# A change to a kernel

A Trainium2 kernel in raw Bass. Each change is traced through the code before it is run; then its result is given, and at the end why.

## The inputs

From the reference program:

~~~python
D_MODEL = 1024
BATCH = 1
SEQ = 256
DEPTH = 2
GRID_W = 64
CTX_LEN = 256
HEAD_DIM = 64
ATTN_SCALE = HEAD_DIM ** -0.5
BLOCK = 128
N_MIX_HEADS = D_MODEL // HEAD_DIM
A_HEADS = N_MIX_HEADS // 2
A_KV_HEADS = A_HEADS // 4
A_WINDOW = 128
B_HEADS = N_MIX_HEADS - A_HEADS
NA_KH_MAX = 8
NA_KW = 16
NA_QCOLS = 16
NA_KCOLS = 32
C_HEADS = D_MODEL // (2 * HEAD_DIM)
C_VDIM = 2 * HEAD_DIM
ROPE_THETA = 10000.0
ROPE_AXIS_DIM = HEAD_DIM // 2
FF_DIM = 256 * math.ceil(8 * D_MODEL / (3 * 256))
N_EXPERTS = 8
TOP_K = 2
EXPERT_FF = 7 * D_MODEL // 2
LN_EPS = 1e-5
N_EVEN = (DEPTH + 1) // 2
N_ODD = DEPTH // 2
DN_ALPHA = (2 * DEPTH) ** 0.25
DN_BETA = (8 * DEPTH) ** -0.25
MASK_VALUE = -1e30
A_Q = A_HEADS * HEAD_DIM
A_KV = A_KV_HEADS * HEAD_DIM
B_W = B_HEADS * HEAD_DIM
AB_SPLITS = [A_Q, A_Q + A_KV, A_Q + 2 * A_KV, A_Q + 2 * A_KV + B_W, A_Q + 2 * A_KV + 2 * B_W]
AB_IN = A_Q + 2 * A_KV + 3 * B_W
AB_OUT = A_Q + B_W
C_QK = C_HEADS * 2 * HEAD_DIM
~~~

The reference program's inputs, by name, type and shape:

~~~text
x: float32 [1, 256, 1024]
c: float32 [1, 1024]
ctx: float32 [1, 256, 1024]
c_ctx: float32 [1024]
w_mod: float32 [2, 1024, 6144]
b_mod: float32 [2, 6144]
ln_g: float32 [2, 2, 1024]
ln_b: float32 [2, 2, 1024]
w_in_ab: float32 [1, 1024, 2304]
w_out_ab: float32 [1, 1024, 1024]
sink_a: float32 [1, 8]
rpb_b: float32 [1, 8, 15, 31]
w_in_c: float32 [1, 1024, 3072]
w_out_c: float32 [1, 1024, 1024]
lam_c: float32 [1, 4, 64]
subln_c: float32 [1, 128]
w_ffn_up: float32 [1, 1024, 5632]
w_ffn_down: float32 [1, 2816, 1024]
w_router: float32 [1, 1024, 8]
w_exp_up: float32 [1, 8, 1024, 7168]
w_exp_down: float32 [1, 8, 3584, 1024]
~~~

## The kernel

This version passes the check below. Parts that the changes do not touch are left out, as marked.

~~~python
import math
from contextlib import ExitStack
import numpy as np
import concourse.bass as bass
from concourse import mybir
F32 = mybir.dt.float32
F32R = mybir.dt.float32r
U32 = mybir.dt.uint32
I32 = mybir.dt.int32
ALU = mybir.AluOpType
ACT = mybir.ActivationFunctionType
AX = mybir.AxisListType
P = 128
D = 1024
KT = D // P
SEQ = 256
CTX = 256
# ... lines 18 to 31 left out
FT = FF // P
DU = 1 + (FT - 2) // 4
# ... lines 34 to 40 left out
LAM_INIT = 0.8 - 0.6 * math.exp(-0.3)
# ... lines 42 to 49 stand in the diff
DR = 2 * ROWS - 1
# ... lines 51 to 57 stand in the diff
PARTS = SEQ // LANE
# ... lines 59 to 66 left out
def shape_constants():
    cn = np.zeros((P, C_ALL), np.float32)
# ... lines 69 to 78 left out
    half = HD // 2
# ... lines 80 to 82 left out
    ang = np.concatenate([ar, ar, ac, ac], -1).astype(np.float32)
    ang = np.concatenate([ang, ang], -1).T
    cn[:, C_COS:C_COS + SEQ] = np.cos(ang)
# ... lines 86 to 91 stand in the diff
    cm[:, M_TRI:M_TRI + P] = np.triu(np.ones((P, P), np.float32), 1)
    cm[:, M_IOTA:M_I32] = np.arange(M_I32 - M_IOTA, dtype=np.float32)
    cm[:, M_I32:M_I32 + P] = np.arange(P) % LANE
    cm[:, M_ONE:M_ONE + P] = 1.0
    cm[:, M_SUM:M_SUM + LANE] = np.tile(np.eye(LANE, dtype=np.float32), (P // LANE, 1))
# ... lines 97 to 114 left out
def trunk(nc, x, ctx_in, vecs, consts, item_consts, w_mod, ln_g, ln_b, w_in_ab, w_out_ab, sink_a, rpb, w_in_c,
          w_out_c, lam_c, subln, w_up, w_down, w_router, w_eup, w_edown, out):
    ctx = ExitStack()
    with ctx:
        base = 16512
        def sb(name, shape, dt, off):
            return nc.alloc_sbuf_tensor_at(name, shape, dt, offset=base + off)
        def sem(name):
            return ctx.enter_context(nc.semaphore(name))
        K = 1024
        X = sb("X", [P, BLK, D], F32, 0)
        HH = sb("HH", [P, KT, TOK], F32R, 16 * K)
        HL = sb("HL", [P, KT, TOK], F32R, 32 * K)
        ROWS_AT = sb("ROWS_AT", [P, KT, TOK], F32, 32 * K)
        RAW = sb("RAW", [P, RING, CW], F32, 48 * K)
        WH = sb("WH", [P, 2, CW], F32R, 80 * K)
        WL = sb("WL", [P, 2, CW], F32R, 96 * K)
        CN = sb("CN", [P, C_ALL], F32, 112 * K)
# ... lines 133 to 135 left out
        VT = sb("VT", [P, 160], F32, o); o += 640
        ST = sb("ST", [P, KT, LANE], F32, o); o += 1024
        MODC = sb("MODC", [P, DEPTH, 48, 2], F32, o); o += 768
# ... lines 139 to 141 left out
        SM = sb("SM", [P, 384], F32, o); o += 1536
        IDX = sb("IDX", [P, 2, 8], U32, o); o += 64
        R0 = 125 * K
# ... lines 145 to 152 left out
        V1 = sb("V1", [P, BLK, D], F32, R0 + 32 * K)
# ... lines 154 to 159 stand in the diff
        OSBX = sb("OSBX", [P, D], F32, R0 + 52 * K)
# ... lines 161 to 238 left out
        BACKR = sb("BACKR", [P, NS, 2 * P], F32R, 112 * K + 512)
# ... lines 240 to 256 left out
        CM = sb("CM", [P, CM_ALL], F32, R0 + 60 * K)
# ... lines 258 to 272 left out
        ACC = [sb(f"ACC{i}", [P, 512], F32, at) for i, at in enumerate((108 * K, 110 * K, R0 + 82624, o))]
# ... lines 274 to 308 left out
        PS = ctx.enter_context(nc.psum_tensor("PS", [P, 8, 512], F32))
        fbias = nc.dram_tensor("bias_rows", [B_HEADS * DR, GRID_W, ZL], F32, kind="Internal").ap()
        ident = CN[:, C_ID:C_ID + P]
# ... lines 312 to 340 stand in the diff
                move_chunk(w_out_ab[0], nh * 512, kh)
        C_UP = len(chunks)
# ... lines 343 to 345 left out
        C_DN = len(chunks)
# ... lines 347 to 350 left out
        C_IN1 = len(chunks)
# ... lines 352 to 357 left out
        C_OUT1 = len(chunks)
        for nh in range(2):
            for kh in range(2):
                move_chunk(w_out_c[0], nh * 512, kh)
# ... lines 362 to 375 stand in the diff
        early = [("weight", 0), ("weight", 1)]
        pos = {key: i for i, key in enumerate(key for key in loads if key not in early)}
        def raw(kind, c):
            if (kind, c) in early:
                return RAWF[:, c, :]
            return RAW[:, pos[kind, c] % RING, :]
        def landed(kind, c):
            if (kind, c) in early:
                return s_early[c], 16
            return s_landed[pos[kind, c] % RING], 16 * (pos[kind, c] // RING + 1)
# ... lines 386 to 398 left out
        s_stz = sem("silu_c_pad_zeroed")
# ... lines 400 to 410 stand in the diff
        s_zero = sem("zero_tile_ready")
# ... lines 412 to 422 left out
        s_sc = sem("scores_in_psum")
# ... lines 424 to 461 left out
        s_prod = sem("up_product_in_psum")
# ... lines 463 to 525 left out
        s_lame = sem("lambda_exp_done")
# ... lines 527 to 533 stand in the diff
        def n_keys(l, b):
            return CTX if l == 0 and b < 2 else TOK
# ... lines 536 to 542 stand in the diff
            return ((0, 1), (6, 7))[q][half]
# ... lines 544 to 585 left out
        PROD, QW = 7, CW // 2
        NPROD = PROD * (FT // 2 - 1)
# ... lines 588 to 614 left out
        def place(c):
            return c % 2 if c < C_DN else (c + 1) % 2
# ... lines 617 to 816 left out
        def _(gp):
# ... lines 818 to 858 left out
            for part in (0, 1, 3):
                gp.memset(ACC[part][:, :], 0.0).then_inc(s_ini, 1)
# ... lines 861 to 863 left out
        def _(pe):
            mm = nc.tensor.matmul
# ... lines 866 to 874 left out
            nc.tensor.transpose(PS[:, 7, 112:160], VRN[:, :], CN[0:48, C_ID:C_ID + 48]).then_inc(s_vt, 1)
            def mod_columns(u):
                pe.wait_ge(s_modrow, u + 1)
                bank, at = column_place(u)
                for h in range(2):
                    last = nc.tensor.transpose(PS[:, bank, at + h * P:at + (h + 1) * P], mod_row(u)[:, h, :], ident)
                last.then_inc(s_modcol, 1)
# ... lines 882 to 888 stand in the diff
                for k in range(2):
                    for j in range(4):
# ... lines 891 to 896 stand in the diff
                    if dt >= 6:
# ... lines 898 to 902 left out
            def first_half(t, w, j, ks):
                for k in ks:
                    if t == 0:
                        pe.wait_ge(s_hr, k + 1)
                    cols = slice(j * P, (j + 1) * P)
                    mm3(PS[:, tile_bank(0, t), :], kview("s", WH[:, w, :])[:, k, cols], kview("s", WL[:, w, :])[:, k, cols],
                        HH[:, k, :], HL[:, k, :], k == 0, False)
            pe.wait_ge(s_silu, 2)
            pe.wait_ge(s_stz, 1)
            turn_tokens(range(0, 4))
# ... lines 913 to 919 stand in the diff
            mod_chunk(MQ + 1)
            pe.wait_ge(s_modc, 1)
            turn_tokens(range(4, 6))
            first_half(1, 0, 1, range(0, 4))
# ... lines 924 to 930 stand in the diff
            first_half(3, 1, 1, range(0, 4))
# ... lines 932 to 950 left out
            def h_halves():
                for n, b in enumerate(ln_blocks(0)):
# ... lines 953 to 963 left out
                    for dt in range(KT):
                        bank, at = half_place(1, turn, dt)
# ... lines 966 to 968 left out
                            last.then_inc(s_hps, 1)
# ... lines 970 to 977 stand in the diff
                    last = nc.tensor.transpose(PS[:, bank, at + n * P:at + (n + 1) * P],
# ... lines 979 to 981 left out
            def turn_context(part):
# ... lines 983 to 987 left out
                for dt in range(4 * part, 4 * part + 4):
                    bank, at = half_place(2, 1, dt)
# ... lines 990 to 993 left out
            def early_pair(ps, h, w, q, toks):
# ... lines 995 to 997 left out
                for j in range(2):
                    cols = slice(j * P, (j + 1) * P)
# ... lines 1000 to 1019 left out
            def project(l):
# ... lines 1021 to 1044 left out
                for kind in plan:
# ... lines 1046 to 1064 left out
                    else:
                        toks = lat if (l == 1 and kind == "q") else every
                        for j in range(2):
# ... lines 1068 to 1073 stand in the diff
                        if t[0] + b - t0 >= PB:
                            pe.wait_ge(s_qdr, t[0] + b - PB + 1)
                    for kh in range(2):
                        w = split_ready(c)
                        for b in range(BLK):
                            for k in range(4):
                                tk = slice(b * P, (b + 1) * P)
                                last = mm3(PS[:, tile_bank(l, t[0] + b), :], HH[:, kh * 4 + k, tk], HL[:, kh * 4 + k, tk],
                                           kview("m", WH[:, w, :])[:, k, :], kview("m", WL[:, w, :])[:, k, :],
                                           kh == 0 and k == 0, kh == 1 and k == 3)
                            if kh == 1:
# ... lines 1085 to 1095 stand in the diff
                    nk = n_keys(0, b)
# ... lines 1097 to 1114 left out
                def weigh(i, b, g, pair):
# ... lines 1116 to 1119 left out
                    for kt in range(nk // P):
                        for h in range(2):
                            j = 2 * pair + h
                            last = mm(PS[h * HD:(h + 1) * HD, 4 + i % 2, pair * P:(pair + 1) * P],
                                      values(0, g, j)[:, kt, :], PT0[:, j, kt * P:(kt + 1) * P],
                                      start=(kt == 0), stop=(kt == nk // P - 1))
# ... lines 1126 to 1148 stand in the diff
                    turn(i, b, g, 3)
# ... lines 1150 to 1153 left out
            def attention1():
                pe.wait_ge(s_qdr, NT0 + NT1)
                pe.wait_ge(s_rope, N_ROPE // 2)
                def scores(i):
                    gi, (b, g) = NG0 + i, groups[1][i]
                    for j in range(4):
                        if i >= 1:
                            pe.wait_ge(s_exp, 4 * (gi - 1) + j + 1)
                        qt, half, kt = head_of(1, g, j)
                        hp = slice(half * HD, half * HD + HD)
                        mm(PS[:, S1_BANKS[j], :], QT[hp, qt, b * P:(b + 1) * P], KTT[hp, kt, :],
# ... lines 1165 to 1175 left out
                def weigh(i):
# ... lines 1177 to 1179 left out
                    pe.wait_ge(s_otr, NG0)
# ... lines 1181 to 1188 left out
                def turn_block(q):
                    pe.wait_ge(s_ob, q + 1)
                    pe.wait_ge(s_exp, 4 * (NG0 + NG1))
# ... lines 1192 to 1234 left out
            def ffn():
# ... lines 1236 to 1253 left out
                def product(st, m):
# ... lines 1255 to 1264 left out
                    pe.wait_ge(*quarter_ready(n, s_qlo, s_lo))
                    hi, lo = ((HH[:, 0:4, 0:CTX], HL[:, 0:4, 0:CTX]), (HH[:, 4:8, 0:CTX], HL[:, 4:8, 0:CTX]),
# ... lines 1267 to 1269 left out
                    for j in range(2):
                        cols = slice(j * P, (j + 1) * P)
# ... lines 1272 to 1274 left out
                    last.then_inc(s_prod, 1)
# ... lines 1276 to 1280 left out
                for i, (nh, u, nk, k0) in enumerate(units):
                    w = split_ready(c)
# ... lines 1283 to 1289 stand in the diff
                    for n, b in enumerate(ln_blocks(1)):
                        tk = slice(b * P, (b + 1) * P)
                        for k in range(nk):
                            last = mm3(PS[:, y_bank(1, nh, b), :], down_hi(i)[:, k, tk], down_lo(i)[:, k, tk],
                                       kview(kind, WH[:, w, :])[:, k, :], kview(kind, WL[:, w, :])[:, k, :],
# ... lines 1295 to 1302 stand in the diff
                        last.then_inc(s_dn, 1)
# ... lines 1304 to 1319 stand in the diff
                for k in (0, 4, 1, 5, 2, 6, 3, 7):
# ... lines 1321 to 1324 left out
                    lane = k % 4 * LANE
# ... lines 1326 to 1335 left out
                tri, one = CM[:, M_TRI:M_TRI + P], CM[:, M_ONE:M_ONE + P]
# ... lines 1337 to 1346 left out
                mm(PS[:, 2, 8:16], one, MASKS[:, 0, :], start=False, stop=True).then_inc(s_rk, 1)
                spin(1, 4)
                pe.wait_ge(s_pr, 1)
                mm(PS[0:NC, 3, 16:24], one[0:NC, 0:NC], CMPR, start=True, stop=True).then_inc(s_nd, 1)
# ... lines 1351 to 1681 left out
        def _(act):
            fn = nc.scalar.activation
            done = [0]
            def split(upto):
                for c in range(done[0], min(upto, C_MOE)):
                    act.wait_ge(*landed("weight", c))
                    if c >= 2:
                        act.wait_ge(*used[c - 2])
                    fn(WH[:, place(c), 0:width(c)], raw("weight", c)[:, 0:width(c)], ACT.Copy).then_inc(s_hi, 1)
                    done[0] = c + 1
            act.wait_ge(s_vtc, 1)
            for s in range(2):
                fn(ST[:, :, s], VT[:, 96 + 8 * s:104 + 8 * s], ACT.Silu).then_inc(s_silu, 1)
            def gate_out(p, s):
                for half in range(2):
                    act.wait_ge(s_gps, (0, 4, 8, 10)[p] + (2 * (1 - s if p == 0 else s) if p < 2 else 0) + half + 1)
                    dst = GATE3 if p == 3 else GATE[:, s, :]
                    fn(dst[:, half * 512:(half + 1) * 512], PS[:, gate_bank(p, s, half), :], ACT.Copy)\
# ... lines 1700 to 1706 stand in the diff
                for dt in dts:
                    act.wait_ge(s_hps, dt + 1)
                    fn(F[:, dt, :], PS[:, token_bank(dt), :], ACT.Copy).then_inc(s_xt, 1)
            def modulate_first(half):
                act.wait_ge(s_xt, 4 * half + 4)
                act.wait_ge(s_modc, half + 1)
                for dt in (4 * half + 2, 4 * half + 3):
                    for s, lo in ((1, 0), (0, CTX)):
# ... lines 1715 to 1731 stand in the diff
                        if h == 3 and s == 1:
# ... lines 1733 to 1743 left out
            def project(l):
                t = 0 if l == 0 else NT0
                for c, tiles in projection(l):
# ... lines 1747 to 1749 left out
                    for cols, dst in tiles:
                        act.wait_ge(s_qps, t + 1)
                        if isinstance(dst, str):
                            for kv in range(A_KV):
                                for half in range(2):
                                    last = fn(KTT[half * HD:(half + 1) * HD, kv, :],
                                              PS[kv * HD:(kv + 1) * HD, tile_bank(l, t), cols], ACT.Copy)
                            last.then_inc(s_qdr, 1)
# ... lines 1758 to 1763 stand in the diff
                gs = groups[0]
# ... lines 1765 to 1774 left out
                def block_hi(i):
                    b, g = gs[i]
# ... lines 1777 to 1782 stand in the diff
                for j in range(4):
                    exps(0, gs[0][0], j)
                for i, (b, g) in enumerate(gs):
# ... lines 1786 to 1790 left out
                    for j in range(4):
                        n = 4 * i + j
                        act.wait_ge(s_ptp, n + 1)
# ... lines 1794 to 1802 stand in the diff
                    block_hi(i)
            def attention1():
                def exps(i):
                    gi = NG0 + i
                    for j in range(4):
                        act.wait_ge(s_nm, NG0 + 4 * i + j + 1)
                        fn(S[:, gi % 2, j, :], PS[:, S1_BANKS[j], :], ACT.Exp, bias=NM(gi)[:, j:j + 1],
                           scale=-1.0, accum_out=SU(gi)[:, j:j + 1]).then_inc(s_exp, 1)
                def turned(i):
                    for j in range(2):
                        n = pts_before(NG0 + i) + j
                        act.wait_ge(s_ptp, n + 1)
                        fn(PT[:, n % 2, :], PS[:, 2 + n % 2, :], ACT.Copy).then_inc(s_ptc, 1)
                def squares(i):
                    q, g = i // 4, i % 4
                    act.wait_ge(s_osb, i + 1)
                    for h in range(2):
                        at = 2 * g + h
                        fn(TQ[:, :], osb1(q)[:, at * P:(at + 1) * P], ACT.Square,
                           accum_out=SS(q)[:, at:at + 1]).then_inc(s_sqa, 1)
# ... lines 1823 to 1947 left out
            for st in range(1, FT // 2):
# ... lines 1949 to 1951 left out
                act.wait_ge(s_prod, n + 1)
                act.wait_ge(s_mul, 2 * st)
                fn(COMB[:, :], PS[:, product_bank(n), :], ACT.Copy).then_inc(s_first, 1)
# ... lines 1955 to 1959 left out
                if st == FT // 2 - 1:
                    act.wait_ge(s_prod, n + 4)
# ... lines 1962 to 1970 left out
            for i in range(len(units)):
                if i == 0:
                    gate_out(1, 0)
                    gate_out(1, 1)
# ... lines 1975 to 1984 stand in the diff
            h_router()
            act.wait_ge(s_lp, 1)
            fn(LSUM[:, :], PS[:, 4, 0:SEQ], ACT.Copy).then_inc(s_ll, 1)
# ... lines 1988 to 1991 left out
            def gathered(i, half):
                act.wait_ge(s_gat, i * 2 + (half + 1))
                for dt in range(4 * half, 4 * half + 4):
                    at = dt % 4 * SMALLS
# ... lines 1996 to 2007 left out
            def out_hi(j, nh, i, end):
# ... lines 2009 to 2011 left out
                fn(YSH[:, j, :], PS[:, 4 + j, :], ACT.Identity, bias=SM[:, 373:374], scale=SLOTW(j)).then_inc(s_y, 1)
            def out_last_hi(j):
                act.wait_ge(s_yg, j + 1)
                fn(YSH[:, j, :], YG[:, j, :], ACT.Identity, bias=SM[:, 373:374], scale=SLOTW(j)).then_inc(s_yh, 1)
# ... lines 2016 to 2190 left out
        def _(dve):
# ... lines 2192 to 2196 left out
            def link(ins):
                ins.then_inc(chain_sem[0], 1)
                chain[0] += 1
                dve.wait_ge(chain_sem[0], term[0] + chain[0])
            def split(upto):
                for c in range(done[0], min(upto, C_MOE)):
                    dve.wait_ge(s_hi, c + 1)
                    n = width(c)
                    v.tensor_tensor(WL[:, place(c), 0:n], raw("weight", c)[:, 0:n], WH[:, place(c), 0:n].bitcast(F32),
                                    ALU.subtract).then_inc(s_lo, 1)
                    done[0] = c + 1
# ... lines 2208 to 2210 left out
            for l in range(DEPTH):
                for seg in (1, 4):
                    at = VT[:, l * 48 + seg * 8:l * 48 + seg * 8 + 8]
                    link(v.tensor_scalar(at, at, 1.0, None, ALU.add))
            def mod_columns(u):
                dve.wait_ge(s_modcol, u + 1)
                bank, at = column_place(u)
                ps = PS[:, bank, at:at + 256].rearrange("p (h j q) -> p h j q", h=2, j=4)[:, :, :, 0:2]
                if u < MOD_PRE:
                    cols = MODC[:, 0, 0:16, :].rearrange("p (h u j) s -> p h u j s", h=2, u=2)[:, :, u, :, :]
                    bias = VT[:, 0:16].rearrange("p (h u j) -> p h u j", h=2, u=2)[:, :, u, :]
                else:
                    l, seg = divmod(u, 6)
                    cols = MODC[:, l, seg * 8:seg * 8 + 8, :].rearrange("p (h j) s -> p h j s", h=2)
# ... lines 2225 to 2232 stand in the diff
                            last = v.tensor_scalar(F[:, dt, lo:lo + 256], F[:, dt, lo:lo + 256], MODC[:, 0, 8 + dt, s:s + 1],
                                                   MODC[:, 0, dt, s:s + 1], ALU.mult, ALU.add)
                        link(last)
                    else:
                        dve.wait_ge(s_hf, 4 * half + 2 * (j - 1))
# ... lines 2238 to 2249 stand in the diff
            first_split(1)
# ... lines 2251 to 2270 left out
            def h_split(h, turn, ks):
                    half, toks = half_tokens(h, turn)
                    for k in ks:
                        dve.wait_ge(s_hf, h_before[h] + turn * KT + k + 2)
                        link(v.tensor_copy(HH[:, k:k + 2, toks], F[:, k:k + 2, toks]))
                        v.tensor_tensor(HL[:, k:k + 2, toks], F[:, k:k + 2, toks],
                                        HH[:, k:k + 2, toks].bitcast(F32), ALU.subtract).then_inc(s_hr, 1)
# ... lines 2278 to 2302 left out
            def attention0():
# ... lines 2304 to 2354 left out
                def block_lo(i):
# ... lines 2356 to 2358 left out
                    v.tensor_tensor(HL[:, 2 * g:2 * g + 2, b * P:(b + 1) * P],
                                    PS[:, 4 + i % 2, 0:256].rearrange("p (j q) -> p j q", j=2),
                                    hd.bitcast(F32), ALU.subtract).then_inc(s_otr, 1)
# ... lines 2362 to 2365 left out
                for i, (b, g) in enumerate(gs):
# ... lines 2367 to 2378 stand in the diff
                def front(i, js=range(4)):
                    gi = NG0 + i
# ... lines 2381 to 2397 left out
                def back(i):
                    gi, g = NG0 + i, i % 4
                    dve.wait_ge(s_ops, 2 * NG0 + i + 1)
# ... lines 2401 to 2413 left out
                def block_lo(q):
                    b = 2 + q
                    for half in range(2):
                        dve.wait_ge(s_oth, NG0 + 2 * q + half + 1)
                        dst = slice(half * 4, half * 4 + 4)
                        v.scalar_tensor_tensor(HL[:, dst, b * P:(b + 1) * P],
# ... lines 2420 to 2425 stand in the diff
                for i in range(NG1):
# ... lines 2427 to 2445 left out
            def residual_block(p, nh, b, between=None):
# ... lines 2447 to 2449 left out
                if p == 1:
                    dve.wait_ge(s_dn, nh * (DU + 3) + DU + i)
# ... lines 2452 to 2523 left out
            def fold_router():
                g, b = (VT[:, 112 + 8 * (4 + r):120 + 8 * (4 + r)] for r in range(2))
                shift, scale = (MODC[:, 1, 8 * (3 + r):8 * (4 + r), 0] for r in range(2))
                link(v.tensor_tensor(MODF[:, 0, :], scale, b, ALU.mult))
                v.tensor_tensor(MODF[:, 0, :], MODF[:, 0, :], shift, ALU.add)
                v.tensor_tensor(MODF[:, 1, :], scale, g, ALU.mult).then_inc(s_modf, 1)
            def mixer(l):
                for i, (c, _) in enumerate(projection(l)):
# ... lines 2532 to 2534 left out
                    if i >= 1:
# ... lines 2536 to 2543 stand in the diff
                else:
# ... lines 2545 to 2558 left out
            def product_lo(i):
                nh, u, nk, k0 = units[i]
                dve.wait_ge(s_gh, i + 1)
                if i == 1:
                    dve.wait_ge(s_prod, NPROD - 1)
                v.tensor_tensor(down_lo(i)[:, 0:nk, :], GT[:, k0:k0 + nk, :], down_hi(i)[:, 0:nk, :].bitcast(F32),
                                ALU.subtract).then_inc(s_gl, 1)
# ... lines 2566 to 2571 left out
            def token_sum_lo(n, dst, x, hi):
                dve.wait_ge(s_shi, n + 1)
                v.tensor_tensor(dst, x, hi.bitcast(F32), ALU.subtract).then_inc(s_slo, 1)
# ... lines 2575 to 2670 left out
                weight_sum(st, 2)
# ... lines 2672 to 2689 stand in the diff
            v.memset(SM[:, 245:246], 0.0).then_inc(s_y, 6)
            v.memset(SM[:, 246:247], 0.0).then_inc(s_sused, SPI)
# ... lines 2692 to 2704 left out
            v.tensor_tensor(DIF, M8[:, :, 1], M8[:, :, 0], ALU.subtract).then_inc(s_gx, 1)
# ... lines 2706 to 2985 left out
def in_chunks(w, axes):
    w = w.transpose(axes)
    return np.ascontiguousarray(w).reshape(*w.shape[:-2], CW)
# ... lines 2989 to 2993 left out
def kernel(**inputs):
    import concourse.bacc as bacc
    from concourse.bass_utils import run_bass_kernel_spmd
    given = {k: np.ascontiguousarray(v) for k, v in inputs.items()}
# ... lines 2998 to 3001 left out
    given["w_mod"] = mod_chunks(given["w_mod"])
# ... lines 3003 to 3008 stand in the diff
    arrays, args = {}, []
    for name in INPUTS:
        a = given[name]
        arrays["in_" + name] = a
        args.append(nc.dram_tensor("in_" + name, a.shape, mybir.dt.from_np(a.dtype), kind="ExternalInput").ap())
    args.append(nc.dram_tensor("out_0", (1, SEQ, D), F32, kind="ExternalOutput").ap())
    trunk(nc, *args)
    return run_bass_kernel_spmd(nc, [arrays], core_ids=[0]).results[0]["out_0"]
~~~

## The check

Each version is built for the chip and then run in the instruction-level simulator with its race detector on. The run must end, and the outputs must be finite and agree with the reference within bounds. A version can fail by a data race, a semaphore race, a deadlock, NaN or inf, wrong values, a read of memory that it has not written, or a refusal by the build. The simulator fills memory that was never written with NaN and refuses most reads of bytes that still belong to an earlier tile.

## Change 1, to the kernel above

~~~diff
--- before.py
+++ after.py
@@ -42,8 +42,8 @@
 CW = 2048
 MOD_UNITS = 12
 MQ = 4
-MOD_PRE, MOD_ATT, MOD_DOWN = 2, 7, 2
-MOD_LAST = MOD_PRE + MOD_ATT + MOD_DOWN
+MOD_PRE, MOD_ATT0, MOD_ATT = 2, 4, 4
+SUMMED = (2, 3, 8, 9, 10, 11)
 LANE = 32
 RING = 4
 MRING = 8
@@ -51,7 +51,8 @@
 DC = 2 * NKW - 1
 ZL = 2 * GRID_W - 1
 C_ID, C_MA, C_MB, C_COS, C_SIN, C_IOTA = 0, 128, 640, 704, 960, 1216
-C_ALL = 1224
+C_ONE, LANES_ONE = 1224, 64
+C_ALL = C_ONE + LANES_ONE
 NS = 3
 BIG = 2 * P
 SMALLS = NS * LANE
@@ -86,6 +87,8 @@
     turned_sign = np.where(np.arange(P) // 16 % 2 == 0, -1.0, 1.0)[:, None].astype(np.float32)
     cn[:, C_SIN:C_SIN + SEQ] = np.sin(ang) * turned_sign
     cn[:, C_IOTA:C_IOTA + 8] = np.arange(8, dtype=np.float32)
+    for lane in range(2):
+        cn[:, C_ONE + lane * LANE + lane] = 1.0
     return cn
 def item_constants():
     cm = np.zeros((P, CM_ALL), np.float32)
@@ -154,6 +157,12 @@
         TQ = sb("TQ", [P, P], F32, R0 + 48 * K)
         S = sb("S", [P, 2, 4, 512], F32, R0 + 58 * K)
         SX = sb("SX", [P, 4, 512], F32, 80 * K)
+        SW = sb("SW", [P, 4, 512], F32, 96 * K)
+        MSUM0 = sb("MSUM0", [P, 2, D], F32, R0 + 66 * K)
+        MSUM1 = sb("MSUM1", [P, 2, D], F32, 32 * K)
+        MSUM2 = sb("MSUM2", [P, 2, D], F32, R0 + 60 * K)
+        ROWS0 = sb("ROWS0", [P, 2, 2, P], F32, R0 + 80 * K)
+        ROWS1 = sb("ROWS1", [P, 2, P], F32, R0 + 56 * K)
         PT = sb("PT", [P, 2, 512], F32, R0 + 74 * K)
         PT0 = sb("PT0", [P, 4, 512], F32, R0 + 74 * K)
         OSB = sb("OSB", [P, D], F32, R0 + 78 * K)
@@ -312,29 +321,38 @@
         def mod_row(u):
             if u < MOD_PRE:
                 return ROWS_PRE[:, u, 0:256].rearrange("p (h q) -> p h q", h=2)
+            if u < MOD_ATT0:
+                return ROWS0[:, u % 2, :, :]
+            if u >= 10:
+                return ROWS1[:, :, :]
             return ROWS_AT[:, 4 + u % 2 * 2:6 + u % 2 * 2, TOK - P:TOK]
         def mod_place(u):
             if u < MOD_PRE:
                 return 6 + u, 0
-            if u < MOD_PRE + MOD_ATT:
-                return 7, 0
-            return (u % 2, 0) if u < MOD_LAST else (4, 0)
+            return {8: 0, 9: 4}.get(u, 7), 0
         def column_place(u):
             if u < MOD_PRE:
                 return 2 + u, 0
-            if u < MOD_PRE + MOD_ATT:
-                return 6, 0
-            return (2 + u % 2, 0) if u < MOD_LAST else (6, 0)
+            return {8: 2}.get(u, 6), 0
+        def mod_sum(u, lane):
+            if u < MOD_ATT0:
+                return MSUM0[:, lane, :]
+            return (MSUM1 if u < 10 else MSUM2)[:, u % 2, :]
+        def mod_lanes(u):
+            return range(2 if u < MOD_ATT0 else 1)
+        def summed_at(part, step):
+            steps = {"in": {i: [4 * 2 + i - 1] for i in range(1, 9)},
+                     "down": {1: [32], 2: [33], 3: [34, 35], 4: [36, 37], 5: [38, 39]},
+                     "in1": {3: [40], 4: [41], 5: [42], 6: [43], 7: [44], 8: [45], 9: [46, 47]}}
+            return steps[part].get(step, [])
         chunks = []
         def stat_chunk(w, n0):
             chunks.append(("s", w[:, n0:n0 + 256].rearrange("(k p) n -> p k n", p=P)))
         def move_chunk(w, n0, kh):
             chunks.append(("m", w[kh * 512:(kh + 1) * 512, n0:n0 + 512].rearrange("(k p) n -> p k n", p=P)))
-        wi = w_in_ab[0]
-        for n0 in (0, 256, 512, 768, 1024, 1280, 1536):
-            stat_chunk(wi, n0)
-        move_chunk(wi, 1792, 0)
-        move_chunk(wi, 1792, 1)
+        for c in range(9):
+            k = 8 if c < 7 else 4
+            chunks.append(("s" if c < 7 else "m", w_in_ab[c].rearrange("p (k n) -> p k n", k=k)))
         C_OUT0 = len(chunks)
         for nh in range(2):
             for kh in range(2):
@@ -362,14 +380,17 @@
         C_MOE = len(chunks)
         loads = []
         m_next = 0
-        for part in (("mod", 0), ("mod", 1), ("mod", 2), ("weight", 0), ("mod", 3), ("weight", 1),
+        for part in (("mod", 0), ("mod", 1), ("mod", 2), ("mod", 3), ("weight", 0), ("weight", 1),
                      ("mod", 4), ("mod", 5), ("mod", 6), ("mod", 7)):
             loads.append(part)
             m_next += part[0] == "mod"
         for c in range(2, C_MOE):
             loads.append(("weight", c))
-            chunks_here = {C_OUT0: MQ * MOD_ATT, C_DN + DU + 4: 2, C_DN + DU + 5: 2}
-            for _ in range(chunks_here.get(c, 2 * (C_DN + 2 < c <= C_DN + 2 + 2 * MOD_DOWN))):
+            mods_here = len(summed_at("in", c - 1)) if 2 <= c <= C_OUT0 else 0
+            mods_here += MQ * MOD_ATT * (c == C_OUT0)
+            mods_here += len(summed_at("down", c - C_DN - 2)) if C_DN < c < C_IN1 else 0
+            mods_here += len(summed_at("in1", c - C_IN1 - 1)) if C_IN1 < c < C_OUT1 else 0
+            for _ in range(mods_here):
                 loads.append(("mod", m_next))
                 m_next += 1
         assert m_next == MOD_UNITS * MQ
@@ -400,11 +421,15 @@
         s_modused = sem("mod_chunk_used")
         s_hi = sem("weights_hi_ready")
         s_lo = sem("weights_lo_ready")
+        s_hihalf = sem("first_weights_half_hi_ready")
+        s_lohalf = sem("first_weights_half_lo_ready")
         s_khalf = sem("first_contraction_half_used")
         s_fold = sem("norm_rows_folded")
         s_vt = sem("vectors_transposed")
         s_vtc = sem("vectors_copied")
         s_silu = sem("silu_c_ready")
+        s_modsum = sem("mod_products_summed")
+        s_modred = sem("mod_sums_in_psum")
         s_modrow = sem("mod_row_copied")
         s_modcol = sem("mod_columns_in_psum")
         s_modc = sem("mod_columns_ready")
@@ -527,7 +552,7 @@
         s_dve = sem("vector_chain")
         groups = [[(b, g) for b in range(4) for g in range(4)], [(b, g) for b in (2, 3) for g in range(4)]]
         NG0 = len(groups[0])
-        assert 2 * MOD_ATT <= NG0 - 2 and MOD_LAST + 1 == MOD_UNITS
+        assert MQ * MOD_ATT - 3 <= NG0 - 3 and MOD_PRE + MOD_ATT + len(SUMMED) == MOD_UNITS
         g_base = [0, NG0]
         pt_base = [0, 4 * NG0]
         NPT = 4 * NG0 + 2 * len(groups[1])
@@ -536,7 +561,7 @@
         def pts_before(gi):
             return 4 * gi if gi <= NG0 else 4 * NG0 + 2 * (gi - NG0)
         def probs0(gi):
-            return SX[:, :, :] if gi % 3 == 2 else S[:, gi % 3, :, :]
+            return (S[:, 0, :, :], SW[:, :, :], SX[:, :, :])[gi % 3]
         S1_BANKS = (0, 1, 7, 6)
         NG1 = len(groups[1])
         def turn1_bank(q, half):
@@ -882,7 +907,7 @@
             def mod_chunk(m):
                 u, q = divmod(m, MQ)
                 bank, at = mod_place(u)
-                if q == 0 and MOD_PRE < u < MOD_PRE + MOD_ATT:
+                if q == 0 and u >= MOD_ATT0:
                     pe.wait_ge(s_modrow, u)
                 pe.wait_ge(*landed("mod", m))
                 w = raw("mod", m).rearrange("p (k j n) -> p k j n", k=2, j=4)
@@ -891,6 +916,17 @@
                         last = mm(PS[j * LANE:(j + 1) * LANE, bank, at:at + 256], ST[:, 2 * q + k, :], w[:, k, j, :],
                                   start=(q == 0 and k == 0), stop=(q == MQ - 1 and k == 1))
                 last.then_inc(s_modused, 1)
+            def mod_reduce(u):
+                bank, at = mod_place(u)
+                pe.wait_ge(s_modsum, SUMMED.index(u) + 1)
+                pe.wait_ge(s_modrow, u)
+                for lane in mod_lanes(u):
+                    one = CN[:, C_ONE + lane * LANE:C_ONE + (lane + 1) * LANE]
+                    for j in range(4):
+                        last = mm(PS[j * LANE:(j + 1) * LANE, bank, at:at + 256], one,
+                                  mod_sum(u, lane)[:, j * 256:(j + 1) * 256],
+                                  start=lane == 0, stop=lane == len(mod_lanes(u)) - 1)
+                last.then_inc(s_modred, 1)
             def turn_tokens(dts):
                 for dt in dts:
                     pe.wait_ge(s_x[dt // 4], 64)
@@ -913,7 +949,7 @@
             for m in range(MQ):
                 mod_chunk(m)
             mod_columns(0)
-            pe.wait_ge(s_lo, 1)
+            pe.wait_ge(s_lohalf, 1)
             first_half(0, 0, 0, range(0, 2))
             mod_chunk(MQ)
             first_half(0, 0, 0, range(2, 4))
@@ -924,7 +960,7 @@
             turn_tokens(range(6, KT))
             mod_chunk(MQ + 2)
             mod_chunk(MQ + 3)
-            pe.wait_ge(s_lo, 2)
+            pe.wait_ge(s_lohalf, 2)
             first_half(2, 1, 0, range(0, 4))
             pe.wait_ge(s_xt, KT)
             mod_columns(1)
@@ -970,8 +1006,8 @@
             def turn_latents(n):
                 if n == 0:
                     pe.wait_ge(s_yread, y_read[1] + 4)
-                    pe.wait_ge(s_modrow, MOD_UNITS)
-                    pe.wait_ge(s_modc, MOD_UNITS)
+                    pe.wait_ge(s_modrow, 10)
+                    pe.wait_ge(s_modc, 10)
                 pe.wait_ge(s_xh, ln_before[1] + n + 1)
                 for dt in range(KT):
                     bank, at = half_place(2, 0, dt)
@@ -1068,6 +1104,12 @@
                             tile(toks.stop - toks.start, standing(w, plain(j * P), toks))
                     if c in (C_IN1 + 1, C_IN1 + 2):
                         turn_context(c - C_IN1 - 1)
+                    if c == 4:
+                        mod_reduce(2)
+                    if c == 6:
+                        mod_columns(2)
+                    if c == C_IN1 + 7:
+                        mod_reduce(10)
                     c += 1
                 for nh in range(1 if l == 0 else 2):
                     for b in range(BLK):
@@ -1085,11 +1127,18 @@
                                 last.then_inc(s_qps, 1)
                         if kh == 0:
                             last.then_inc(s_khalf, 1)
+                        if c == C_IN1 + 9:
+                            mod_columns(10)
+                        if c == C_IN1 + 10:
+                            mod_reduce(11)
+                        if c == C_IN1 + 11:
+                            pe.wait_ge(s_modc, 11)
+                            mod_columns(11)
                         c += 1
                     t[0] += BLK
             def attention0():
                 gs = groups[0]
-                mod_chunk(MQ * MOD_PRE)
+                mod_reduce(3)
                 pe.wait_ge(s_qdr, NT0)
                 pe.wait_ge(s_rope, N_ROPE0 // 2)
                 def scores(gi, b, g, units):
@@ -1126,23 +1175,25 @@
                     last.then_inc(s_ops, 1)
                 for i in range(2):
                     scores(i, *gs[i], (0, 1))
-                    mod_chunk(MQ * MOD_PRE + 1 + i)
+                    mod_chunk(MQ * MOD_ATT0 + i)
                     scores(i, *gs[i], (2, 3))
                 for i, (b, g) in enumerate(gs):
                     if i + 2 < len(gs):
                         scores(i + 2, *gs[i + 2], (0, 1))
-                    if i % 2 == 1 and i < 2 * MOD_ATT:
-                        u = MOD_PRE + i // 2
+                    if i == 0:
+                        mod_columns(MOD_ATT0 - 1)
+                    if i % 4 == 1 and i < MQ * MOD_ATT - 2:
+                        u = MOD_ATT0 + i // 4
                         pe.wait_ge(s_modc, u)
                         mod_columns(u)
-                    if 1 <= i < 2 * MOD_ATT - 1:
-                        mod_chunk(MQ * MOD_PRE + 2 * i + 2)
+                    if i == 0:
+                        mod_chunk(MQ * MOD_ATT0 + 2)
                     turn(i, b, g, 0)
                     turn(i, b, g, 1)
-                    if i < 2 * MOD_ATT - 1:
-                        mod_chunk(MQ * MOD_PRE + 2 * i + 3)
-                    if i == 2 * MOD_ATT:
-                        pe.wait_ge(s_modc, MOD_PRE + MOD_ATT)
+                    if i < MQ * MOD_ATT - 3:
+                        mod_chunk(MQ * MOD_ATT0 + i + 3)
+                    if i == NG0 - 2:
+                        pe.wait_ge(s_modc, MOD_ATT0 + MOD_ATT)
                         pe.wait_ge(s_scd, 4 * NG0)
                         gates(0)
                     turn(i, b, g, 2)
@@ -1283,7 +1334,7 @@
                     pe.wait_ge(s_gl, i + 1)
                     if i == DU:
                         pe.wait_ge(s_gate, 8)
-                        pe.wait_ge(s_modc, MOD_LAST)
+                        pe.wait_ge(s_modc, 9)
                     kind = chunks[c][0]
                     if i == 0:
                         pe.wait_ge(s_comb, NPROD - 2)
@@ -1295,8 +1346,6 @@
                                        u == 0 and k == 0, u == DU - 1 and k == nk - 1)
                         if u == DU - 1:
                             last.then_inc(s_dn, 1)
-                        if i in (3, 5) and n == 1:
-                            mod_columns(MOD_PRE + MOD_ATT + i // 2 - 1)
                         if (nh, u) == (1, DU - 1) and n >= 2:
                             turn_latents(n - 2)
                     if u < DU - 1:
@@ -1304,16 +1353,16 @@
                     if i == 0:
                         pe.wait_ge(s_mul, FT)
                         gates(1)
-                    if 1 <= i <= 2 * MOD_DOWN:
+                    if i == 3:
                         pe.wait_ge(s_gate, 8)
-                        for n in range(2):
-                            mod_chunk(MQ * (MOD_PRE + MOD_ATT) + 2 * (i - 1) + n)
-                    if i in (DU + 2, DU + 3):
+                        mod_reduce(8)
+                    if i == 4:
+                        mod_columns(8)
+                    if i == DU + 2:
                         pe.wait_ge(s_yread, y_read[1] + 3)
-                        for n in range(2):
-                            mod_chunk(MQ * MOD_LAST + 2 * (i - DU - 2) + n)
-                    if i == DU + 4:
-                        mod_columns(MOD_LAST)
+                        mod_reduce(9)
+                    if i == DU + 3:
+                        mod_columns(9)
                     c += 1
             def router():
                 pe.wait_ge(s_wr, 16)
@@ -1700,7 +1749,10 @@
                         .then_inc(s_gate, 1)
             def mod_row_out(u):
                 bank, at = mod_place(u)
-                act.wait_ge(s_modused, MQ * u + MQ)
+                if u in SUMMED:
+                    act.wait_ge(s_modred, SUMMED.index(u) + 1)
+                else:
+                    act.wait_ge(s_modused, MQ * u + MQ)
                 fn(mod_row(u), PS[:, bank, at:at + 256].rearrange("p (h q) -> p h q", h=2), ACT.Copy)\
                     .then_inc(s_modrow, 1)
             def tokens_out(dts):
@@ -1715,17 +1767,24 @@
                         last = fn(F[:, dt, lo:lo + 256], F[:, dt, lo:lo + 256], ACT.Identity,
                                   bias=MODC[:, 0, dt, s:s + 1], scale=MODC[:, 0, 8 + dt, s:s + 1])
                     last.then_inc(s_hf, 2)
+            def first_hi(c, half, ready):
+                cols = slice(half * CW // 2, (half + 1) * CW // 2)
+                act.wait_ge(*landed("weight", c))
+                fn(WH[:, place(c), cols], raw("weight", c)[:, cols], ACT.Copy).then_inc(ready, 1)
             tokens_out(range(0, 4))
-            split(1)
             mod_row_out(0)
+            first_hi(0, 0, s_hihalf)
             modulate_first(0)
-            split(2)
+            first_hi(1, 0, s_hihalf)
+            first_hi(0, 1, s_hi)
+            first_hi(1, 1, s_hi)
+            done[0] = 2
             tokens_out(range(4, KT))
             mod_row_out(1)
             modulate_first(1)
             def h_phase(h):
                 l, seg = h // 2, 3 * (h % 2)
-                act.wait_ge(s_modc, MOD_UNITS)
+                act.wait_ge(s_modc, 10)
                 for dt in range(KT):
                     act.wait_ge(s_hps, h_before[h] + dt + 1)
                     for s, lo in ((1, 0), (0, CTX)):
@@ -1758,6 +1817,12 @@
                         else:
                             fn(dst, PS[:, tile_bank(l, t), cols], ACT.Copy).then_inc(s_qdr, 1)
                         t += 1
+                    if c == 4:
+                        mod_row_out(2)
+                    if c == C_IN1 + 7:
+                        mod_row_out(10)
+                    if c == C_IN1 + 10:
+                        mod_row_out(11)
                     if c == C_IN1:
                         modulate(2, 1, range(0, 4))
             def attention0():
@@ -1777,6 +1842,7 @@
                     act.wait_ge(s_ops, 2 * i + 2)
                     fn(HH[:, 2 * g:2 * g + 2, b * P:(b + 1) * P],
                        PS[:, 4 + i % 2, 0:256].rearrange("p (j q) -> p j q", j=2), ACT.Copy).then_inc(s_oth, 1)
+                mod_row_out(MOD_ATT0 - 1)
                 act.wait_ge(s_lam, 1)
                 fn(LT[:, 2:4], LT[:, 0:2], ACT.Exp).then_inc(s_lame, 1)
                 sinks(0, gs[0][1])
@@ -1794,9 +1860,9 @@
                         if i >= 1 and j % 2 == 0:
                             act.wait_ge(s_ops, 2 * (i - 1) + j // 2 + 1)
                         fn(PT0[:, j, 0:nk], PS[:, 2 + n % 2, 0:nk], ACT.Copy).then_inc(s_ptc, 1)
-                    if i % 2 == 0 and i < 2 * MOD_ATT:
-                        mod_row_out(MOD_PRE + i // 2)
-                    if i == 2 * MOD_ATT:
+                    if i % 4 == 0 and i < MQ * MOD_ATT - 3:
+                        mod_row_out(MOD_ATT0 + i // 4)
+                    if i == NG0 - 2:
                         gate_out(0, 1)
                     if i == NG0 - 1:
                         gate_out(0, 0)
@@ -1975,10 +2041,10 @@
                 split(min(C_DN + i + 3, C_IN1 + 1))
                 if i + 2 < len(units):
                     product_hi(i + 2)
-                if i in (2, 4):
-                    mod_row_out(MOD_PRE + MOD_ATT + i // 2 - 1)
+                if i == 4:
+                    mod_row_out(8)
                 if i == DU + 3:
-                    mod_row_out(MOD_LAST)
+                    mod_row_out(9)
             root_table()
             norm_latents()
             mixer(1)
@@ -2225,8 +2291,32 @@
                     at = l * 48 + seg * 8
                     bias = VT[:, at:at + 8].rearrange("p (h j) -> p h j", h=2)
                 v.tensor_tensor(cols, ps, bias.unsqueeze(3).to_broadcast([P, 2, 4, 2]), ALU.add).then_inc(s_modc, 1)
-            def first_split(half):
-                for j in range(4):
+            def mod_products(part, step):
+                for m in summed_at(part, step):
+                    u, q = divmod(m, MQ)
+                    w = raw("mod", m).rearrange("p (k n) -> p k n", k=2)
+                    if q == 0:
+                        dve.wait_ge(s_silu, 2)
+                        if u < MOD_ATT0:
+                            dve.wait_ge(s_modred, SUMMED.index(u))
+                        elif u < 10:
+                            dve.wait_ge(s_prod, NPROD)
+                    dve.wait_ge(*landed("mod", m))
+                    for k in range(2):
+                        for lane in mod_lanes(u):
+                            acc, s = mod_sum(u, lane), ST[:, 2 * q + k, lane:lane + 1]
+                            if (q, k) == (0, 0):
+                                last = v.tensor_scalar(acc, w[:, k, :], s, None, ALU.mult)
+                            else:
+                                last = v.scalar_tensor_tensor(acc, w[:, k, :], s, acc, ALU.mult, ALU.add)
+                            if (k, lane) != (1, mod_lanes(u)[-1]):
+                                link(last)
+                    last.then_inc(s_modused, 1)
+                    dve.wait_ge(s_modused, m + 1)
+                    if q == MQ - 1:
+                        v.memset(SM[:, 220:221], 0.0).then_inc(s_modsum, 1)
+            def first_split(half, js=range(4)):
+                for j in js:
                     dt = 4 * half + j
                     if j < 2:
                         for s, lo in ((1, 0), (0, CTX)):
@@ -2238,12 +2328,21 @@
                     link(v.tensor_copy(HH[:, dt, :], F[:, dt, :]))
                     v.tensor_tensor(HL[:, dt, :], F[:, dt, :], HH[:, dt, :].bitcast(F32),
                                     ALU.subtract).then_inc(s_hr, 1)
-            split(1)
+            def first_lo(c, half, hi, ready):
+                cols = slice(half * CW // 2, (half + 1) * CW // 2)
+                dve.wait_ge(hi, c + 1)
+                v.tensor_tensor(WL[:, place(c), cols], raw("weight", c)[:, cols], WH[:, place(c), cols].bitcast(F32),
+                                ALU.subtract).then_inc(ready, 1)
             mod_columns(0)
             dve.wait_ge(s_modc, 1)
             dve.wait_ge(s_xt, 4)
-            first_split(0)
-            split(2)
+            first_split(0, (0,))
+            first_lo(0, 0, s_hihalf, s_lohalf)
+            first_split(0, (1, 2, 3))
+            first_lo(1, 0, s_hihalf, s_lohalf)
+            first_lo(0, 1, s_hi, s_lo)
+            first_lo(1, 1, s_hi, s_lo)
+            done[0] = 2
             mod_columns(1)
             dve.wait_ge(s_modc, 2)
             dve.wait_ge(s_xt, KT)
@@ -2367,12 +2466,14 @@
                     if i + 1 < len(gs):
                         front(i + 1, *gs[i + 1])
                     normalise(i)
-                    if i % 2 == 1 and i < 2 * MOD_ATT:
-                        mod_columns(MOD_PRE + i // 2)
+                    if i == 0:
+                        mod_columns(MOD_ATT0 - 1)
+                    if i % 4 == 1 and i < MQ * MOD_ATT - 2:
+                        mod_columns(MOD_ATT0 + i // 4)
                     if i >= 1:
                         block_lo(i - 1)
                 block_lo(NG0 - 1)
-                dve.wait_ge(s_modc, MOD_PRE + MOD_ATT)
+                dve.wait_ge(s_modc, MOD_ATT0 + MOD_ATT)
                 fold(0, 3, 0)
                 fold(1, 0, 1).then_inc(s_fold, 1)
             def attention1():
@@ -2420,6 +2521,7 @@
                                                PS[:, turn1_bank(q, half), :].rearrange("p (j q) -> p j q", j=4),
                                                SUBC[:, :], HH[:, dst, b * P:(b + 1) * P].bitcast(F32),
                                                ALU.mult, ALU.subtract).then_inc(s_otr, 1)
+                mod_columns(11)
                 front(0)
                 front(1)
                 combine(0)
@@ -2536,8 +2638,15 @@
                         rope(l, i - 1)
                     if l == 1 and 2 <= i < 2 + BLK:
                         spread(1, i - 2)
+                    mod_products("in1" if l else "in", i)
                     if l == 0 and i == 5:
                         mask_biases()
+                    if l == 0 and i == 7:
+                        mod_columns(2)
+                    if l == 1 and i == 10:
+                        mod_columns(10)
+                        dve.wait_ge(s_modc, 11)
+                        fold_router()
                 dve.wait_ge(s_rope, (N_ROPE0 if l == 0 else N_ROPE) // 2)
                 if l == 0:
                     attention0()
@@ -2672,18 +2781,17 @@
             product_lo(1)
             stage_product(FT // 2 - 1)
             for i in range(len(units)):
-                if i in (3, 5):
-                    mod_columns(MOD_PRE + MOD_ATT + i // 2 - 1)
                 split(min(C_DN + i + 3, C_IN1 + 1))
                 if i + 2 < len(units):
                     product_lo(i + 2)
+                mod_products("down", i)
+                if i == 5:
+                    mod_columns(8)
                 if i == DU:
                     dve.wait_ge(s_ln, 4)
                     residual(1, 0)
-                if i == DU + 3:
-                    mod_columns(MOD_LAST)
-                    dve.wait_ge(s_modc, MOD_LAST)
-                    fold_router()
+                if i == DU + 5:
+                    mod_columns(9)
             norm_latents()
             mixer(1)
             v.memset(SM[:, 244:245], 0.0).then_inc(s_blo, BPI)
@@ -3003,6 +3111,9 @@
     w = given["w_exp_up"].reshape(NE, 4, 2, P, 2, EFF // 512, 512).transpose((0, 5, 1, 3, 2, 4, 6))
     given["w_exp_up"] = np.ascontiguousarray(w).reshape(NE, EFF // 512, 4, P, CW)
     given["w_exp_down"] = in_chunks(given["w_exp_down"].reshape(NE, EFF // 512, 4, P, 2, 512), (0, 4, 1, 3, 2, 5))
+    w = given["w_in_ab"].reshape(D, 2304)
+    given["w_in_ab"] = np.concatenate([in_chunks(w[:, :1792].reshape(KT, P, 7, 256), (2, 1, 0, 3)),
+                                       in_chunks(w[:, 1792:].reshape(2, 4, P, 512), (0, 2, 1, 3))]).reshape(9, P, CW)
     given["consts"] = shape_constants()
     given["item_consts"] = item_constants()
     nc = bacc.Bacc("TRN2", target_bir_lowering=False, num_devices=1)
~~~

### Trace

1. Hunks in order.
- Constants: MOD_PRE 2, MOD_ATT0 4, MOD_ATT 4, SUMMED (2,3,8..11). CN gains 64 columns holding two one-hot-lane blocks of ones.
- Buffers: SW over WL slot 0, MSUM0 over S[:,1], MSUM1 over HL k 0-3, MSUM2 over S, ROWS0 over PT0, ROWS1 at R0+56K.
- mod_row, mod_place and column_place are remapped; `summed_at` is new; w_in_ab is read in pre-chunked form; the load order changes.
- Semaphores: s_hihalf, s_lohalf, s_modsum, s_modred. probs0 is rotated over S0, SW, SX.
- PE: mod_reduce, half-chunk waits, reduces and columns inside project, attention0 and the down loop; turn_latents waits 10.
- ACT: first_hi, moved row copies, h_phase waits 10.
- DVE: mod_products, first_lo, moved columns, fold_router moved into mixer(1), `mod_columns(11)` at the head of attention1.
- Host: w_in_ab is re-laid out.

2. Host layout. AB_IN is 512+256+1536 = 2304. `reshape(KT, P, 7, 256)` with axes (2,1,0,3) gives (7,P,8,256), then (7,P,2048). The tail `reshape(2, 4, P, 512)` with (0,2,1,3) gives (2,P,4,512). Together they make nine chunks, which `"p (k n) -> p k n"` with k 8 or 4 reads back exactly. This closes.

3. Arithmetic of the sums. A mod chunk is (k j n) = (2,4,256), so `"p (k n)"` with k=2 gives 1024 columns ordered j*256+n. The DVE accumulates w[:,k,:]*ST[:,2q+k,lane], and mod_reduce multiplies by a block whose column `lane` is all ones. Row lane of quadrant j then receives the partition sum. With two lanes, start is set on lane 0 for each quadrant j, and lane 1 adds there. The Trainium skill's PSUM page says the bits are cleared per bank and quadrant, so quadrant j+1's start leaves quadrant j alone. For u≥8 only lane 0 is summed, so s=1 holds bias alone; `fold_router` uses s=0. No printed reader needs s=1 there.

4. Does s_modused keep one order with two engines incrementing? m 0-7 are PE, 8-15 DVE, 16-31 PE, 32-47 DVE. PE's m=16 waits s_modrow 4, which follows s_modred 2, s_modsum 2 and then m=15. DVE's m=32 follows its own wait for s_modc 8 in attention0. Each hand-over is ordered.

5. First chunks. PE waits s_lohalf 1 and reads k 0..3, which is columns 0-1023, exactly half 0. The second half is published by s_lo. Even if an unseen reader only waits s_hr ≥ 5, those increments come from `first_split(1)`, issued on DVE after `first_lo(1, 1, s_hi, s_lo)`. On ACT, hihalf 1 comes before modulate_first(0) and hihalf 2 after; the DVE order is matching, so there is no cycle.

6. Attention0 trips. m=16, 17 go in the scores prologue; i=0 takes 18 and 19; i=1..12 take 20..31. ACT copies rows at i=0,4,8,12 (u 4-7), with row 4 waiting s_modused 20, reached at PE i=0. PE and DVE columns are at i=1,5,9,13. At i=14 s_modc 8 is available. ROWS0 slot 1 overlays PT0 j=3: PE's mod_columns(3) at i=0 is ahead of the transposes that ACT waits for with `act.wait_ge(s_ptp, n + 1)`. This closes.

7. MSUM0 and SW. MSUM0 is S[:,1], R0+66K to 74K, which probs0 no longer uses in layer 0. SW is WL slot 0 (96K to 104K). Chunk 9 sits in slot 1, and chunk 10 reaches WL slot 0 only after s_hi 11, behind ACT's attention0 work. This closes on the printed order.

8. Columns in bank 6 for u=2 then u=3: DVE reads u=2 at i=7, then produces m=15 at i=8, and PE's mod_reduce(3) waits s_modsum 2 before mod_columns(3). That guards the overwrite. Bank 7 was already written before the s_qdr wait at attention0's start in the passing code, so the tail of layer 0's tiles avoids it. tile_bank itself is left out.

9. Down loop. m 32-35 are summed by DVE i=3; PE reduces u=8 after unit 3 in bank 0, and columns follow at i=4 in bank 2. DVE reads at i=5 and PE waits s_modc 9 at i=DU=6. u=9 uses banks 4 and 6 after s_yread +3; turn_latents waits s_modc 10, supplied at DVE i=11. The down_lo addresses are left out, so the MSUM1 overlap with them is not decided.

10. Layer 1. u=10 is complete at DVE step 6 and reduced at C_IN1+7. Its columns are at C_IN1+9, and DVE reads at i=10. u=11 completes at step 9, is reduced at C_IN1+10 and copied to ROWS1. That copy waits s_modred 6, which is behind PE's reads of row 10 in ROWS1. MSUM2 lies in S, first written by exps(0), which comes after DVE's front(0). These close.

11. Who protects the u=11 columns? PE, at C_IN1+11, runs `pe.wait_ge(s_modc, 11)` and `mod_columns(11)`, putting the transposes in bank 6, columns 0-255, and raising s_modcol to 12. The only DVE reader is `mod_columns(11)` just before `front(0)` in attention1, which raises s_modc to 12.

PE then enters attention1 with `pe.wait_ge(s_qdr, NT0 + NT1)` and `pe.wait_ge(s_rope, N_ROPE // 2)`. scores(0) writes `PS[:, S1_BANKS[j], :]` with S1_BANKS = (0, 1, 7, 6), so j=3 is a full-bank write of bank 6. The s_exp guard is only under `if i >= 1`.

12. Do those two waits imply the DVE read? DVE itself waits the same s_rope value, `(N_ROPE0 if l == 0 else N_ROPE) // 2`, before it calls attention1, so that value is reached before its mod_columns(11). s_qdr is raised by the tile copies of the projection, printed on ACT, which do not wait for s_modc 12. front(0) comes after the read, but it consumes the scores, so its signals cannot gate scores(0). The call of scores(0) is in left-out lines, yet the diff adds no wait for s_modc 12 there. The wait for 12 in turn_latents was lowered to 10, and it preceded this point anyway.

13. Consequence: PE's matmul into bank 6 and DVE's read of bank 6 are unordered. The PSUM page of the Trainium skill says a TensorE write and a VectorE read of one bank and quadrant at once collide, and any order other than read-first also destroys the columns. Bank 7 is safe: mod_columns(11) on PE waited s_modrow 12 first.

14. Weighing. Unseen places (tile_bank, projection entries, down_lo) could hide another fault, but none is shown. The missing order on bank 6 is present on every schedule, and the race detector should report it when scores(0), j=3, meets the u=11 column read. Wrong layer-1 gate values would be the later symptom. The forecast is a data race.

Verdict before the run: it fails with a data race (chance of passing: 10 in 100).

### Result

The version failed with a data race.

~~~text
PsumBankConflict: PSUM bank conflict (core 0): PE WRITE(PS) and the earlier DVE READ(PS) both use PSUM bank 6, partitions 0-31, and nothing orders them: the earlier instruction is DVE instruction #923 and engine PE is only synchronized with DVE instructions through #918.
Prior Instruction I-17813 : DVE TensorTensor wait:S[mod_columns_in_psum]>=12 out=[dt.float32@MODC_60_set+176:[[192, 128], [1, 16]]] in=[dt.float32@PS_set+3072:[[4096, 128], [32, 8], [1, 2]], dt.float32@VT_58_set+88:[[160, 128], [1, 8], [0, 2]]] op=AluOpType.add  update:S[mod_columns_ready]++1
Current Instruction I-8166 :  PE Matmult out=[dt.float32@PS_set+3072:[[4096, 128], [1, 512]]] in=[dt.float32@KTT_70_set+262656:[[4096, 64], [1, 512]], dt.float32@QT_69_set+262912:[[4096, 64], [1, 128]]] start_tensor_calc=True stop_tensor_calc=True tile_size=(64, 128) tile_position=(64, 0)  update:S[scores_in_psum]++1
~~~

## Trying a fix

Steps 11 to 13 found it: DVE instruction #923 is the u=11 bias add reading `PS_set+3072`, which is bank 6 (6*512), and the PE Matmult is scores(0), j=3. PE's only order with DVE ends at #918, so `attention1` needs a wait for `s_modc` 12.

~~~diff
--- before.py
+++ after.py
@@ -1206,4 +1206,5 @@
                 pe.wait_ge(s_qdr, NT0 + NT1)
                 pe.wait_ge(s_rope, N_ROPE // 2)
+                pe.wait_ge(s_modc, MOD_UNITS)
                 def scores(i):
                     gi, (b, g) = NG0 + i, groups[1][i]
~~~

The twelfth `s_modc` increment is the reported DVE read's own, so scores(0) now follows it. PE raises `s_modcol` to 12 before `attention1`, and DVE reads before `front(0)`, so no cycle appears. The wait also puts the last MODC columns before later PE gate work. The remaining risk is a second fault in the layer 1 tail that the stop hid, such as a reuse of ROWS1 or S, since their later users are partly left out. Chance of passing: 82 in 100.

The patched version passed the check.

The run confirms that a PE wait for `s_modc` at 12, ahead of scores(0), closes the reported conflict with no deadlock; the patched version was not run on a chip. This cures the fault and keeps the whole change. It gives up one overlap: the matmuls for j=0, 1 and 2, in banks 0, 1 and 7, now also wait for the bank 6 read. By the printed order, the same wait just before j=3 would also serve.

## Why change 1 failed

The deciding rule is the checker's bank-conflict rule, and the PSUM page of the Trainium skill agrees: a TensorE write and a VectorE read in one bank and quadrant collide. Before the change, `turn_latents` waited `s_modc` for MOD_UNITS, well ahead of layer 1's scores; the change lowers it to 10 and moves the u=11 read to the head of DVE's `attention1`. A chip is exposed too: nothing prevents an overlap, or a score write landing before the read.

The trace in hindsight. The forecast of the trace was right. Steps 11 and 12 decided it, and they hold: same read, same write, same bank, and the missing `s_modc` 12.

Steps 5, 7, 8, 9 and 12 lean on left-out lines: the reader of the second weight half, the slot reuse, `tile_bank`, the `down_lo` addresses, and the calls of `scores`. The patched version differs from the failing one only by the added wait, which settles those doubts for the checker alone. The trace named no second fault, and the run showed none.

To carry over. When a change moves a PSUM read later or lowers a semaphore wait, take the next write to that bank by another engine and find what orders that write after the read: a wait that needs the read's own increment, or one that needs something which itself follows the read. A wait whose count can be reached before the read gives no such order.
